# A change to a kernel

A Trainium2 kernel in raw Bass. Each change is traced through the code before it is run; then its result is given, and at the end why.

## The inputs

From the reference program:

~~~python
D_MODEL = 1024
BATCH = 1
SEQ = 256
DEPTH = 2
GRID_W = 64
CTX_LEN = 256
N_BRANCH = 4
WA = 256
CONF_K = 31
NA_HEADS = 4
NA_HEAD_DIM = 64
WB = NA_HEADS * NA_HEAD_DIM
NA_WIN_ROWS = 8
NA_WIN_COLS = 16
ATTN_SCALE = NA_HEAD_DIM ** -0.5
WC = 256
SC_K = 3
WD = 256
HY_ORDER = 2
HY_SHORT_K = 3
HY_PE_BANDS = 16
HY_PE_DIM = 1 + 2 * HY_PE_BANDS
HY_FILT_HID = 64
HY_FAST_DECAY = 0.3
HY_SLOW_DECAY = 1.5
HY_DECAY_TARGET = 1e-2
D_FF = 2816
N_MOD = 9
LN_EPS = 1e-5
ALPHA = (2 * DEPTH) ** 0.25
BETA = (8 * DEPTH) ** -0.25
OFF_A = 0
OFF_Q = OFF_A + 2 * WA
OFF_K = OFF_Q + WB
OFF_V = OFF_K + WB
OFF_SB = OFF_V + WB
OFF_SC = OFF_SB + WC
OFF_SX = OFF_SC + WC
OFF_HV = OFF_SX + WC
OFF_G = OFF_HV + (1 + HY_ORDER) * WD
P_IN = OFF_G + N_BRANCH * D_MODEL
kernel_name = 'hybrid_conv_na_hyena_diffusion_block'
~~~

## The kernel

This version passes the check below. Parts that the changes do not touch are left out, as marked.

~~~python
import math
from contextlib import ExitStack
import numpy as np
import concourse.bass as bass
from concourse import mybir
F32 = mybir.dt.float32
F32R = mybir.dt.float32r
ACT = mybir.ActivationFunctionType
ALU = mybir.AluOpType
AX = mybir.AxisListType
P = 128
D = 1024
KD = D // P
SEQ = 256
TOK = 2 * SEQ
DEPTH = 2
# ... lines 17 to 21 left out
WB = 256
# ... lines 23 to 28 left out
GRID_W = 64
# ... lines 30 to 33 left out
ORDER = 2
PE_DIM = 33
FH = 64
LN_EPS = 1e-5
ALPHA = (2 * DEPTH) ** 0.25
TWO_PI = 2.0 * math.pi
PI_HI = 6.28125
PI_LO = TWO_PI - PI_HI
PI_IN = 3.1415925
ROUND = 1.5 * 2.0 ** 23
P_IN = 6912
M_G = 22
VROW = {"b_mod": (0, 0), "b_in": (0, 72),
# ... lines 47 to 49 left out
NG = 3
# ... lines 51 to 55 left out
MOD_FIRST = 16
def plan():
# ... lines 58 to 68 left out
    for l in range(DEPTH):
# ... lines 70 to 73 left out
        for m in range(KD):
            proj.add(u + 5 * m + 2)
        u += 5 * KD
        at["wout", l] = u
        u += KD
        ffn(2 * l + 1)
# ... lines 80 to 85 stand in the diff
    mains = [("a", 0, 0), ("g", 0, 1), ("a", 1, 2), ("g", 1, 3)]
    return [x for i, w in enumerate(mains) for x in ([("m", i, i)] if nmod else []) + [w]]
# ... lines 88 to 105 left out
def win_tokens(l, m):
    return TOK if l < DEPTH - 1 or 6 <= m < 10 else SEQ
def build(nc, a, out):
    ctx = ExitStack()
    with ctx:
        def sb(name, shape, dt=F32):
            return ctx.enter_context(nc.sbuf_tensor(name, shape, dt))
        def sem(name):
# ... lines 114 to 119 stand in the diff
            pass
        Uh = sb("Uh", [P, KD, TOK], F32R)
        Ul = sb("Ul", [P, KD, TOK], F32R)
        with nc.sbuf_tensor("MWORK", [P, 2, KD, P], F32) as mraw:
            pass
        Bh = sb("Bh", [P, 4, BT, TOK], F32R)
        Bl = sb("Bl", [P, 4, BT, TOK], F32R)
        mwh = [Bh[:, 2 + s, :, :].rearrange("p i (k c) -> p (i k) c", c=P) for s in range(2)]
        mwl = [Bl[:, s, :, :].rearrange("p i (k c) -> p (i k) c", c=P) for s in range(2)]
# ... lines 129 to 131 left out
        spec = sb("spec", [P, DEPTH, 2, 2, ORDER, WB])
        dft = sb("dft", [P, 4, 2, SEQ])
# ... lines 134 to 139 left out
        modrow = sb("modrow", [4, 4, P])
# ... lines 141 to 143 left out
        E = sb("E", [P, 5248])
# ... lines 145 to 149 left out
        sq = [E[:, 3072:3584], E[:, 3584:4096]]
# ... lines 151 to 172 left out
        hprod = [E[:, 4096 + 512 * i:4608 + 512 * i] for i in range(2)]
        xrow = Yf.rearrange("p (t n) -> p t n", t=4)
        vrow = Wk[:, 0:768].rearrange("p (l g c) -> p l g c", l=DEPTH, g=NG)
        crow = Wk[0:16, 768:896]
        decay = Wk[:, 1024:2048].rearrange("p (t r c) -> p t r c", t=2, r=2)
        zT = Wk[0:PE_DIM, 2048:2304]
        fw1 = Wk[0:PE_DIM, 2304:2304 + 2 * FH].rearrange("p (l c) -> p l c", l=2)
        fw2 = Wk[0:FH, 2432:2432 + 2 * FH].rearrange("p (l c) -> p l c", l=2)
        fw3 = Wk[0:FH, 2560:4608].rearrange("p (l c) -> p l c", l=2)
# ... lines 182 to 190 stand in the diff
        nmax = small[:, 16:18]
        psumr = small[:, 18:20]
        prec = small[:, 20:22]
        ident, invD, invB, ones = (mats[:, i, :] for i in range(4))
        bank = [ctx.enter_context(nc.psum_tensor(f"bank{i}", [P, 512], F32)) for i in range(8)]
        def col(l, name, i=0, rows=slice(0, P)):
            g, r = VROW[name]
# ... lines 198 to 208 stand in the diff
        unit_done = sem("unit_done")
        zero_done = sem("zero_done")
# ... lines 211 to 215 left out
        x_turned = sem("x_turned")
        x_tile = sem("x_tile")
        sq_tile = sem("sq_tile")
        acc_step = sem("acc_step")
# ... lines 220 to 232 left out
        mrow_done = sem("mrow_done")
        mcol_mm = sem("mcol_mm")
# ... lines 235 to 242 left out
        f_mm = sem("f_mm")
        f_v = sem("f_v")
        f_a = sem("f_a")
# ... lines 246 to 275 left out
        hy_f = sem("hy_f")
# ... lines 277 to 295 left out
        NLN = 6 * DEPTH
        V_TILES = (2, 5)
# ... lines 298 to 308 stand in the diff
        NCV = 8
# ... lines 310 to 317 left out
        def _(sp):
            def unit(u, k, it, per, srcs):
                sp.wait_ge(lo_done, FREE_LO + 2 * (u - 1) + it * (2 * per))
                sp.nop(nofuse=True)
                for lo, n, src in srcs:
# ... lines 323 to 331 stand in the diff
            def mod_src(q, it, step, i):
                l = q // MODT
                return rows(a["w_mod"][l], (q % MODT + i) * P + it * step * P)
            def xload():
# ... lines 336 to 348 stand in the diff
                    sp.wait_ge(unit_done, AT["wout", 0])
                j0 = 0
                for c, n in enumerate(CHUNKS):
                    u0, q0 = AT["in", f, c], MODQ["in", f, c]
                    body = body_in(MOD_IN[f][c])
                    with sp.Fori(0, n // 2) as it:
                        for kind, x, i in body:
                            if kind == "m":
                                mod_unit(q0, it, 4, x)
                            else:
                                src = rows(a["ffn_w_in"][l, s],
# ... lines 360 to 371 left out
            def mixer(l):
# ... lines 373 to 378 left out
                for r in range(ROWS):
                    for h in range(HEADS):
                        off = ((l * HEADS + h) * RPB_R + WIN_ROWS - 1 - r) * RPB_C + WIN_COLS - 1 - (GRID_W - 1)
                        src = bass.AP(tensor=rpb.tensor, offset=rpb.offset + off,
# ... lines 383 to 400 left out
            for l in range(DEPTH):
# ... lines 402 to 404 left out
            for t in range(2):
                sp.wait_ge(o_copy, 2 * (t + 1))
                sp.dma_start(out[0, t * P:(t + 1) * P, :], xrow[:, t, :]).then_inc(s_out, 16)
            sp.wait_ge(s_out, 32)
        @block.gpsimd
# ... lines 410 to 447 stand in the diff
                T = lnt(n)
                for k in range(KD if with_x or n == 0 else KSUM):
                    src = sq[k % 2] if with_x or n == 0 else Y[:, k, :]
                    base = n_acc
                    if with_x:
                        pool.wait_ge(resid, 8 * (n // 2) + k + 1)
                        if k == 0:
                            pool.tensor_copy(acc1[:, 0:T], X[:, k, 0:T]).then_inc(acc_step, 1)
                        else:
                            pool.wait_ge(acc_step, base - 1)
# ... lines 458 to 468 left out
            def masks(l):
# ... lines 470 to 472 left out
                for q in range(2):
                    for half in range(2):
                        rows = slice(GRID_W * half, GRID_W * half + GRID_W)
# ... lines 476 to 488 left out
            def apply_mod(n):
                T = lnt(n)
                pool.wait_ge(nmr_cp, n // 2 + 1)
                for k in range(KD):
                    pool.wait_ge(t_mul, 8 * n + k + 1)
                    pool.tensor_tensor(Y[:, k, 0:T], Y[:, k, 0:T], nmr_all[:, 0:T],
                                       ALU.subtract).then_inc(t_sub, 1)
            sum_sq(0, False)
            apply_mod(0)
            for l in range(DEPTH):
                for sub in range(3):
# ... lines 500 to 503 left out
                        apply_mod(n + 1)
                    if sub == 0:
# ... lines 506 to 511 stand in the diff
                if u >= 2:
                    act.wait_ge(unit_done, u - 1 + it * per)
                for h in range(2):
                    k = slice(h * KD // 2, (h + 1) * KD // 2)
                    nc.scalar.activation(wh[u % 2][:, k, :], raw[u % 2][:, k, :], ACT.Copy).then_inc(hi_done, 1)
            def nxt(u, it=0, per=0):
# ... lines 518 to 530 stand in the diff
            act.wait_ge(turned, 1)
            nc.scalar.activation(cs, bank[2][:, 0:16], ACT.Silu).then_inc(cols_done, 1)
# ... lines 533 to 562 stand in the diff
                T = lnt(n)
                rows = slice(0, T // 4)
                act.wait_ge(stat_mm, 2 * n + 1)
                nc.scalar.activation(var[rows], bank[0][rows, 0:P], ACT.Square).then_inc(stat_cp, 1)
                act.wait_ge(stat_v, 5 * n + 2)
                nc.scalar.activation(var[rows], var[rows], ACT.Sqrt).then_inc(stat_sd, 1)
                if n % 2 == 0:
                    act.wait_ge(stat_all, 2 * n + 2)
                    nc.scalar.activation(nmr_all[:, 0:T], bank[3][:, 0:T], ACT.Copy).then_inc(nmr_cp, 1)
# ... lines 572 to 618 left out
            def ffn(f):
                l, s = f // 2, f % 2
                n = 6 * l + (1 if s == 0 else 5)
                for c, nj in enumerate(CHUNKS):
# ... lines 623 to 653 left out
                    if c < len(CHUNKS) - 1:
                        with act.Fori(0, 2) as it:
                            out_body(it, False)
# ... lines 657 to 675 stand in the diff
                S = streams(l)
                T = S * SEQ
                u0 = AT["win", l]
                for i, m in enumerate(WIN_ORDER):
# ... lines 680 to 682 left out
                    b = col(l, "b_in", m)
                    src = bank[i % 4]
# ... lines 685 to 726 left out
                for i in range(BT):
                    act.wait_ge(c_v, 8 * l + 6 + 2 * i)
                    nc.scalar.activation(cacc[:, i, 0:T], cacc[:, i, 0:T], ACT.Silu, bias=col(l, "conf_be", i),
                                         scale=col(l, "conf_g", i)).then_inc(c_silu, 1)
# ... lines 731 to 772 left out
                with act.Fori(0, KD // 2) as it:
                    for d in range(2):
                        for i, b in enumerate((0, 1, None, 2, 3)):
# ... lines 776 to 781 left out
                            nc.scalar.activation(
                                tt[b % 2][:, 0:T], bank[4 + b][:, 0:T], ACT.Sigmoid,
                                bias=vec[:, l, 0, bass.ds(it * 2 + VROW["b_in"][1] + M_G + KD * b + d, 1)])\
                                .then_inc(sig_done, 1)
                        act.wait_ge(mix_step, mix_at(l, d) + 7 + it * 14)
                        nc.scalar.activation(Uh[:, bass.ds(it * 2 + d, 1), 0:T].rearrange("p o t -> p (o t)"),
                                             acc1[:, 0:T], ACT.Copy).then_inc(m_hi, 1)
                u0 = AT["wout", l]
                for m in range(KD):
# ... lines 791 to 797 stand in the diff
                for sub in range(3):
# ... lines 799 to 803 left out
                    if n in (3, 5):
                        for i in range(2):
                            mhi(MODQ["in", n // 2, 0] + i)
# ... lines 807 to 811 left out
            for i in range(4):
                act.wait_ge(o_turn, i + 1)
                nc.scalar.activation(xrow[:, i // 2, (i % 2) * 512:(i % 2 + 1) * 512], bank[4 + i][:],
                                     ACT.Copy).then_inc(o_copy, 1)
        @block.vector
        def _(dve):
            V = nc.vector
            def lo(u, it=0, per=0):
                for h in range(2):
                    k = slice(h * KD // 2, (h + 1) * KD // 2)
                    dve.wait_ge(hi_done, 2 * u + 1 + h + it * (2 * per))
                    V.tensor_tensor(wl[u % 2][:, k, :], raw[u % 2][:, k, :], wh[u % 2][:, k, :].bitcast(F32),
                                    ALU.subtract).then_inc(lo_done, 1)
            def mlo(q, it=0, step=0):
# ... lines 826 to 831 stand in the diff
            def mod_cols(q0, it, step, nbody, nm):
                dve.wait_ge(mcol_mm, nbody + 1 + it)
                V.tensor_tensor(modv[:, bass.ds(it * step + q0, nm), :],
                                bank[7][:, 0:2 * nm].rearrange("p (i s) -> p i s", s=2),
                                bmod2[:, bass.ds(it * step + q0, nm), :], ALU.add).then_inc(mod_done, 1)
# ... lines 837 to 842 left out
            dve.wait_ge(s4hi, 2)
# ... lines 844 to 851 stand in the diff
                for s in range(2):
# ... lines 853 to 855 left out
            for l in range(DEPTH):
                v = bmod2[:, l * MODT:(l + 1) * MODT, :].rearrange("p (i k) s -> p i (k s)", i=3)
                V.tensor_scalar(v[:, :, 16:32], v[:, :, 16:32], 1.0, None, ALU.add).then_inc(cols_fix, 1)
                for r in (0, 24):
# ... lines 860 to 898 stand in the diff
                            dve.wait_ge(f_v, c)
                            V.tensor_tensor(filt[:, o, :, :], bank[2 + o][:].rearrange("p (r c) -> p r c", r=2),
                                            decay[:, t, :, :], ALU.mult).then_inc(f_v, 1)
                            c += 1
                            dve.wait_ge(f_v, c)
                            V.tensor_tensor(hp[:, t, o, :], filt[:, o, 0, :], filt[:, o, 1, :],
                                            ALU.add).then_inc(f_v, 1)
# ... lines 906 to 921 stand in the diff
                if n in (0, 3, 9):
# ... lines 923 to 928 left out
                V.tensor_tensor(var[part], bank[1][part, 0:P], var[part], ALU.subtract).then_inc(stat_v, 1)
                dve.wait_ge(stat_v, 5 * n + 1)
                V.tensor_scalar(var[part], var[part], 0.0, eps, ALU.max, ALU.add).then_inc(stat_v, 1)
# ... lines 932 to 955 left out
            def apply_mod(n):
# ... lines 957 to 963 left out
                for k in range(KD):
# ... lines 965 to 967 left out
                    if k - 1 in V_TILES:
                        dve.wait_ge(t_sub, 8 * n + k)
                        for s in range(T // SEQ):
                            t = slice(s * SEQ, (s + 1) * SEQ)
                            q = l * MODT + 24 * i + k - 1
# ... lines 973 to 980 stand in the diff
                dve.wait_ge(silu_done, J + 1 + it * 2)
                V.tensor_tensor(sq[x][:, 0:T], tt[x][:, 0:T], bank[2 * x][:, 0:T],
                                ALU.mult).then_inc(prod_done, 1)
                dve.wait_ge(u_hi, J + 1 + it * 2)
                V.tensor_tensor(Ul[:, bass.ds(it * 2 + x, 1), 0:T].rearrange("p o t -> p (o t)"),
                                sq[x][:, 0:T],
                                Uh[:, bass.ds(it * 2 + x, 1), 0:T].rearrange("p o t -> p (o t)").bitcast(F32),
                                ALU.subtract).then_inc(u_lo, 1)
# ... lines 989 to 1004 left out
                    V.tensor_scalar(tt[m % 2][:, 0:T], bank[4 + m % 2][:, 0:T], col(l, "b_out", m), None,
                                    ALU.add).then_inc(out_evac, 1)
# ... lines 1007 to 1069 left out
            def mixer(l):
                S = streams(l)
# ... lines 1072 to 1088 left out
                            V.tensor_scalar(dst, src, w, col(l, "conf_b", i), ALU.mult, ALU.add).then_inc(ctap, 1)
# ... lines 1090 to 1102 left out
                            V.tensor_scalar(dst, src, w, col(l, "hs_b", i), ALU.mult, ALU.add).then_inc(htap, 1)
# ... lines 1104 to 1243 left out
                with dve.Fori(0, KD // 2) as it:
                    for d in range(2):
                        base = mix_at(l, d)
                        for i, b in enumerate((0, 1, None, 2, 3)):
                            u = u0 + 5 * d + i
                            nxt(u, it, 10)
                            for b in {2: (0, 1), 3: (2,), 4: (3,)}.get(i, ()):
# ... lines 1251 to 1260 left out
                                V.tensor_tensor(acc1[:, 0:T], acc1[:, 0:T], acc2[:, 0:T],
                                                ALU.add).then_inc(mix_step, 1)
                        dve.wait_ge(m_hi, 8 * l + d + 1 + it * 2)
                        V.tensor_tensor(Ul[:, bass.ds(it * 2 + d, 1), 0:T].rearrange("p o t -> p (o t)"),
                                        acc1[:, 0:T],
                                        Uh[:, bass.ds(it * 2 + d, 1), 0:T].rearrange("p o t -> p (o t)").bitcast(F32),
                                        ALU.subtract).then_inc(m_lo, 1)
                set_gate(n, modbase(2 * l + 1, "in", 0))
                u0 = AT["wout", l]
# ... lines 1270 to 1276 stand in the diff
                for sub in range(3):
                    n = 6 * l + 2 * sub + 1
# ... lines 1279 to 1291 left out
        def _(pe):
            T_ = nc.tensor
# ... lines 1294 to 1300 left out
            def mod_unit(q, x, it=0, step=0):
                pe.wait_ge(mlo_done, q + 1 + it * step)
                o = bank[6][0:4, x * P:(x + 1) * P]
                for k in range(KD):
                    T_.matmul(o, S4[:, k, :], mwh[q % 2][:, k, :], start=(k == 0), stop=False)
                    i = T_.matmul(o, S4[:, k, :], mwl[q % 2][:, k, :], start=False, stop=(k == KD - 1))
                i.then_inc(munit_done, 1)
            def mod_turn(nbody, nm, it=0):
                pe.wait_ge(mrow_done, nbody + 1 + it)
                if nbody:
                    pe.wait_ge(mod_done, nbody + it)
                for x in range(nm):
                    i = T_.matmul(bank[7][:, 2 * x:2 * x + 2], modrow[:, x, :], sel[:], start=True, stop=True)
# ... lines 1314 to 1348 stand in the diff
                            if t:
# ... lines 1350 to 1366 stand in the diff
                                  start=first, stop=last)
                return m
            def to_all(n):
                T = lnt(n)
                for i in range(2):
                    pe.wait_ge(stat_v, 5 * n + 4 + i)
                    T_.matmul(bank[2 + i][:, 0:T], ones, rows_of[:, i, 0:T], start=True, stop=True)\
                        .then_inc(stat_all, 1)
# ... lines 1375 to 1381 stand in the diff
                m.then_inc(stat_mm, 1)
                if n:
                    for k in range(KSUM, KD):
                        pe.wait_ge(sq_tile, 8 * n + k + 1)
                        mean_of(1, Y[:, k, :], T, k == KSUM, False)
                pe.wait_ge(acc_step, acc_at(n // 2))
# ... lines 1388 to 1446 left out
            def mixer(l):
                S = streams(l)
# ... lines 1449 to 1589 left out
                for m in range(KD):
                    pe.wait_ge(out_evac, FREE + ev + m - 1)
                    for k in range(KD):
                        split_in(u0 + m, k)
# ... lines 1594 to 1601 stand in the diff
                    if sub == 1:
# ... lines 1603 to 1614 left out
def _tables():
# ... lines 1616 to 1624 left out
    dft = np.stack([np.cos(ang), np.sin(ang), np.cos(ang).T / SEQ, np.sin(ang).T / SEQ])
    dft = dft.reshape(4, 2, P, SEQ).transpose(2, 0, 1, 3).astype(f32)
# ... lines 1627 to 1632 left out
    decay = np.stack([dec, back], 1).reshape(2, P, 2, WB).transpose(1, 0, 2, 3)
    bands = np.linspace(1e-4, 15, 16, dtype=f32)
    a = (f32(2.0 * math.pi / SEQ) * tf[:, None]) * bands[None, :]
    zT = np.concatenate([t_norm[:, None], np.cos(a), -np.sin(a)], -1).astype(f32).T
# ... lines 1637 to 1653 left out
~~~

## The check

Each version is built for the chip and then run in the instruction-level simulator with its race detector on. The run must end, and the outputs must be finite and agree with the reference within bounds. A version can fail by a data race, a semaphore race, a deadlock, NaN or inf, wrong values, a read of memory that it has not written, or a refusal by the build. The simulator fills memory that was never written with NaN and refuses most reads of bytes that still belong to an earlier tile.

## Change 1, to the kernel above

~~~diff
--- before.py
+++ after.py
@@ -80,6 +80,12 @@
     assert q == DEPTH * MODT
     return at, modq, proj, u
 AT, MODQ, PROJ, UNITS = plan()
+SETUP = (("m", 0), ("m", 1), ("m", 2), ("m", 3), ("r", 0), ("x",), ("t", 0), ("f", 0, 1), ("m", 4), ("f", 0, 2),
+         ("m", 5), ("m", 6), ("f", 0, 3), ("m", 7), ("r", 1), ("f", 0, 4), ("t", 1), ("m", 8), ("f", 0, 5), ("m", 9),
+         ("f", 0, 6), ("m", 10), ("f", 1, 1), ("m", 11), ("r", 2), ("f", 1, 2), ("t", 2), ("m", 12), ("m", 13),
+         ("f", 1, 3), ("m", 14), ("m", 15), ("r", 3), ("f", 1, 4), ("t", 3))
+FIRST_SLOTS = 8
+N_CONST, N_VEC = 5, 19
 def landed(u):
     return 16 * (u // 2 + 1) + 48 * sum(1 for x in PROJ if x % 2 == u % 2 and x <= u)
 def body_in(nmod):
@@ -114,6 +120,8 @@
             return ctx.enter_context(nc.semaphore(name))
         X = sb("X", [P, KD, TOK])
         Y = sb("Y", [P, KD, TOK])
+        with nc.sbuf_tensor("HWORK", [P, FIRST_SLOTS, KD, P], F32) as mfirst:
+            pass
         Hh = sb("Hh", [P, KD, TOK], F32R)
         Hl = sb("Hl", [P, KD, TOK], F32R)
         with nc.sbuf_tensor("UWORK", [P, 2 * KD * TOK], F32) as Wk:
@@ -182,9 +190,9 @@
         farg = Wk[0:FH, 4608:4864]
         fk = Wk[0:FH, 4864:5120]
         fh = Wk[0:FH, 5120:5376]
-        filt = Wk[:, 5376:6400].rearrange("p (o r c) -> p o r c", o=ORDER, r=2)
-        hp = E[:, 0:1024].rearrange("p (t o c) -> p t o c", t=2, o=ORDER)
-        hm = E[:, 1024:2048].rearrange("p (t o c) -> p t o c", t=2, o=ORDER)
+        filt = E[:, 0:1024].rearrange("p (o r c) -> p o r c", o=ORDER, r=2)
+        hp = Wk[:, 5376:6400].rearrange("p (t o c) -> p t o c", t=2, o=ORDER)
+        hm = Wk[:, 6400:7424].rearrange("p (t o c) -> p t o c", t=2, o=ORDER)
         hsq = E[:, 2048:4096].rearrange("p (r t n) -> p r t n", r=2, t=2)
         fn = E[:, 4096:4608]
         cs = small[:, 0:16]
@@ -198,11 +206,13 @@
             return vec[rows, l, g, r + i:r + i + 1]
         s_c = sem("s_c")
         s_const = sem("s_const")
+        s_vec = sem("s_vec")
         s_xin = sem("s_xin")
         w_landed = [sem(f"w_landed{s}") for s in range(2)]
         hi_done = sem("hi_done")
         lo_done = sem("lo_done")
         m_landed = [sem(f"m_landed{s}") for s in range(2)]
+        mfirst_landed = [sem(f"mfirst_landed{s}") for s in range(FIRST_SLOTS)]
         mhi_done = sem("mhi_done")
         mlo_done = sem("mlo_done")
         munit_done = sem("munit_done")
@@ -298,11 +308,13 @@
         def hfull_at(n, k):
             return sum((KD - len(V_TILES)) * (lnt(x) // SEQ) for x in range(0, n, 2)) + \
                 sum(lnt(n) // SEQ for x in range(k + 1) if x not in V_TILES)
+        def spec_bank(l, i, f):
+            return 4 + f if i == 0 or l == DEPTH - 1 else f
         KSUM = KD - 2
         def acc_at(i):
             return KD + i * (2 * KD + KSUM)
         FS = 6
-        FV = 2 * FS + 12 + 2 + 4
+        FV = 2 * FS + 12 + 4 + 4
         FM = 2 + 4 + 1 + 4
         NHT = 18
         NST = 2 + 6 + 2
@@ -323,9 +335,8 @@
                     sp.dma_start(raw[u % 2][:, lo:lo + n, :], src).then_inc(w_landed[u % 2], 16)
             def mod_unit(q, it, step, i):
                 n = q + i
-                if n >= 2:
-                    sp.wait_ge(mlo_done, n - 1 + it * step)
-                    sp.nop(nofuse=True)
+                sp.wait_ge(mlo_done, n - 1 + it * step)
+                sp.nop(nofuse=True)
                 sp.dma_start(mraw[:, n % 2, :, :], mod_src(q, it, step, i)).then_inc(m_landed[n % 2], 16)
             def rows(w, c0):
                 return w.rearrange("(k p) n -> p k n", p=P)[:, :, bass.ds(c0, P)]
@@ -336,13 +347,13 @@
                 for t in range(2):
                     sp.dma_start(xrow[:, t, :], a["x"][0, t * P:(t + 1) * P, :]).then_inc(s_xin, 16)
                     sp.dma_start(xrow[:, 2 + t, :], a["ctx"][0, t * P:(t + 1) * P, :]).then_inc(s_xin, 16)
-            for i in range(4):
-                mod_unit(0, 0, 0, i)
-                if i == 1:
+            for q in range(MOD_FIRST):
+                if q >= FIRST_SLOTS:
+                    sp.wait_ge(mlo_done, q - FIRST_SLOTS + 1)
+                sp.dma_start(mfirst[:, q % FIRST_SLOTS, :, :], rows(a["w_mod"][0], q * P))\
+                    .then_inc(mfirst_landed[q % FIRST_SLOTS], 16)
+                if q == 1:
                     xload()
-            with sp.Fori(0, MOD_FIRST // 4 - 1) as it:
-                for i in range(4):
-                    mod_unit(4, it, 4, i)
             def ffn(f):
                 l, s = f // 2, f % 2
                 if f in (1, 2):
@@ -410,38 +421,14 @@
         def _(pool):
             pool.memset(Wk[:, 0:1024], 0.0).then_inc(zero_done, 1)
             pool.wait_ge(zero_done, 1)
-            def vload(l, name, src):
-                g, r = VROW[name]
-                n, w = src.shape
-                pool.dma_start(vrow[r:r + n, l, g, 0:w], src).then_inc(s_const, 16)
             pool.dma_start(crow[0:8, :], a["c"].rearrange("b (k p) -> (b k) p", p=P)).then_inc(s_c, 16)
             pool.dma_start(crow[8:16, :], a["c_ctx"].rearrange("(k p) -> k p", p=P)).then_inc(s_c, 16)
             pool.dma_start(mats[:], a["k_mats"]).then_inc(s_c, 16)
+            pool.dma_start(zT, a["k_zT"]).then_inc(s_const, 16)
             pool.dma_start(sel[:], a["k_sel"]).then_inc(s_const, 16)
+            pool.dma_start(decay, a["k_decay"]).then_inc(s_const, 16)
+            pool.dma_start(dft[:], a["k_dft"]).then_inc(s_const, 16)
             pool.dma_start(flip[:], a["k_flip"]).then_inc(s_const, 16)
-            pool.dma_start(dft[:], a["k_dft"]).then_inc(s_const, 16)
-            pool.dma_start(decay, a["k_decay"]).then_inc(s_const, 16)
-            pool.dma_start(zT, a["k_zT"]).then_inc(s_const, 16)
-            for l in range(DEPTH):
-                vload(l, "b_mod", a["b_mod"][l].rearrange("(k p) -> k p", p=P))
-                vload(l, "b_in", a["b_in"][l].rearrange("(k p) -> k p", p=P))
-                vload(l, "ln_g", a["post_ln_g"][l].rearrange("i (k p) -> (i k) p", p=P))
-                vload(l, "ln_b", a["post_ln_b"][l].rearrange("i (k p) -> (i k) p", p=P))
-                vload(l, "conf_w", a["conf_dw_w"][l].rearrange("i (k p) -> (i k) p", p=P))
-                vload(l, "sc_w", a["sc_conv_w"][l].rearrange("i (k p) -> (i k) p", p=P))
-                vload(l, "conf_b", a["conf_dw_b"][l].rearrange("(k p) -> k p", p=P))
-                vload(l, "conf_g", a["conf_ln_g"][l].rearrange("(k p) -> k p", p=P))
-                vload(l, "conf_be", a["conf_ln_b"][l].rearrange("(k p) -> k p", p=P))
-                vload(l, "hy_bias", a["hy_bias"][l].rearrange("i (k p) -> (i k) p", p=P))
-                vload(l, "hs_w", a["hy_sconv_w"][l].rearrange("i (k p) -> (i k) p", p=P))
-                vload(l, "hs_b", a["hy_sconv_b"][l].rearrange("(k p) -> k p", p=P))
-                vload(l, "b_out", a["b_out"][l].rearrange("(k p) -> k p", p=P))
-                vload(l, "hy_b1", a["hy_b1"][l:l + 1])
-                vload(l, "hy_b2", a["hy_b2"][l:l + 1])
-                vload(l, "hy_f", a["hy_freq"][l])
-                pool.dma_start(fw1[:, l, :], a["hy_w1"][l]).then_inc(s_const, 16)
-                pool.dma_start(fw2[:, l, :], a["hy_w2"][l]).then_inc(s_const, 16)
-                pool.dma_start(fw3[:, l, :], a["hy_w3"][l]).then_inc(s_const, 16)
             n_acc = 0
             def sum_sq(n, with_x):
                 nonlocal n_acc
@@ -506,6 +493,30 @@
                         masks(l)
         @block.scalar
         def _(act):
+            def vload(name, src):
+                g, r = VROW[name]
+                n, _, w = src.shape
+                act.dma_start(vrow[r:r + n, :, g, 0:w], src).then_inc(s_vec, 16)
+            act.wait_ge(zero_done, 1)
+            vload("b_mod", a["b_mod"].rearrange("l (k p) -> k l p", p=P))
+            vload("b_in", a["b_in"].rearrange("l (k p) -> k l p", p=P))
+            vload("ln_g", a["post_ln_g"].rearrange("l i (k p) -> (i k) l p", p=P))
+            vload("ln_b", a["post_ln_b"].rearrange("l i (k p) -> (i k) l p", p=P))
+            vload("conf_w", a["conf_dw_w"].rearrange("l i (k p) -> (i k) l p", p=P))
+            vload("sc_w", a["sc_conv_w"].rearrange("l i (k p) -> (i k) l p", p=P))
+            vload("conf_b", a["conf_dw_b"].rearrange("l (k p) -> k l p", p=P))
+            vload("conf_g", a["conf_ln_g"].rearrange("l (k p) -> k l p", p=P))
+            vload("conf_be", a["conf_ln_b"].rearrange("l (k p) -> k l p", p=P))
+            vload("hy_bias", a["hy_bias"].rearrange("l i (k p) -> (i k) l p", p=P))
+            vload("hs_w", a["hy_sconv_w"].rearrange("l i (k p) -> (i k) l p", p=P))
+            vload("hs_b", a["hy_sconv_b"].rearrange("l (k p) -> k l p", p=P))
+            vload("b_out", a["b_out"].rearrange("l (k p) -> k l p", p=P))
+            vload("hy_b1", a["hy_b1"].rearrange("(o l) p -> o l p", o=1))
+            vload("hy_b2", a["hy_b2"].rearrange("(o l) p -> o l p", o=1))
+            vload("hy_f", a["hy_freq"].rearrange("l i p -> i l p"))
+            act.dma_start(fw1, a["hy_w1"].rearrange("l k c -> k l c")).then_inc(s_vec, 16)
+            act.dma_start(fw2, a["hy_w2"].rearrange("l k c -> k l c")).then_inc(s_vec, 16)
+            act.dma_start(fw3, a["hy_w3"].rearrange("l k c -> k l c")).then_inc(s_vec, 16)
             def hi(u, it=0, per=0):
                 step = landed(u + per) - landed(u) if per else 0
                 act.wait_ge(w_landed[u % 2], landed(u) + it * step)
@@ -518,13 +529,19 @@
                 if per or u + 2 < UNITS:
                     hi(u + 2, it, per)
             def mhi(q, it=0, step=0):
-                act.wait_ge(m_landed[q % 2], 16 * (q // 2 + 1) + it * (8 * step))
+                act.wait_ge(m_landed[q % 2], 16 * ((q - MOD_FIRST) // 2 + 1) + it * (8 * step))
+                act.wait_ge(munit_done, q - 1 + it * step)
+                nc.scalar.activation(mwh[q % 2], mraw[:, q % 2, :, :], ACT.Copy).then_inc(mhi_done, 1)
+            def mhi_first(q):
+                act.wait_ge(mfirst_landed[q % FIRST_SLOTS], 16 * (q // FIRST_SLOTS + 1))
                 if q >= 2:
-                    act.wait_ge(munit_done, q - 1 + it * step)
-                nc.scalar.activation(mwh[q % 2], mraw[:, q % 2, :, :], ACT.Copy).then_inc(mhi_done, 1)
+                    act.wait_ge(munit_done, q - 1)
+                nc.scalar.activation(mwh[q % 2], mfirst[:, q % FIRST_SLOTS, :, :], ACT.Copy)\
+                    .then_inc(mhi_done, 1)
             def rows_out(q, n_prev, it, step, nm):
                 act.wait_ge(munit_done, q + 1 + it * step)
-                act.wait_ge(mcol_mm, n_prev + it)
+                if n_prev:
+                    act.wait_ge(mcol_mm, n_prev + it)
                 nc.scalar.activation(modrow[:, 0:nm, :],
                                      bank[6][0:4, 0:nm * P].rearrange("p (i c) -> p i c", i=nm),
                                      ACT.Copy).then_inc(mrow_done, 1)
@@ -533,30 +550,47 @@
             act.wait_ge(cols_done, 1)
             for s in range(2):
                 nc.scalar.activation(S4[:, :, 2 * s], cs[:, 8 * s:8 * s + 8], ACT.Copy).then_inc(s4hi, 1)
-            mhi(0)
-            mhi(1)
+            mhi_first(0)
+            mhi_first(1)
             act.wait_ge(turned, 3)
             for l in range(DEPTH):
                 nc.scalar.activation(vec[:, l, :, :], bank[l][:, 0:NG * P].rearrange("p (g c) -> p g c", g=NG),
                                      ACT.Copy).then_inc(cols_done, 1)
-            for i in range(4):
-                mhi(i + 2)
-            act.wait_ge(munit_done, 4)
-            nc.scalar.activation(modrow[:, 0:4, :], bank[6][0:4, :].rearrange("p (i c) -> p i c", i=4),
-                                 ACT.Copy).then_inc(mrow_done, 1)
-            for k in range(KD):
-                act.wait_ge(x_turned, k + 1)
-                nc.scalar.activation(X[:, k, :], bank[4 + k % 2][:], ACT.Copy, scale=ALPHA).then_inc(x_tile, 1)
-                act.wait_ge(x_tile, k + 1)
-                if k >= 2:
-                    act.wait_ge(acc_step, k - 1)
-                nc.scalar.activation(sq[k % 2][:], X[:, k, :], ACT.Square).then_inc(sq_tile, 1)
-            with act.Fori(0, MOD_FIRST // 4 - 1) as it:
-                for i in range(4):
-                    mhi(6 + i, it, 4)
-                rows_out(7, 1, it, 4, 4)
+            def turn_x():
+                for k in range(KD):
+                    act.wait_ge(x_turned, k + 1)
+                    nc.scalar.activation(X[:, k, :], bank[4 + k % 2][:], ACT.Copy, scale=ALPHA).then_inc(x_tile, 1)
+                    act.wait_ge(x_tile, k + 1)
+                    if k >= 2:
+                        act.wait_ge(acc_step, k - 1)
+                    nc.scalar.activation(sq[k % 2][:], X[:, k, :], ACT.Square).then_inc(sq_tile, 1)
+            def filters(l, step):
+                if step <= 2:
+                    act.wait_ge(f_v, FV * l + FS * step)
+                    nc.scalar.activation(fh, farg, ACT.Sin).then_inc(f_a, 1)
+                elif step == 3:
+                    act.wait_ge(acc_step, KD)
+                    act.wait_ge(f_v, FV * l + 2 * FS + 12)
+                    nc.scalar.activation(hsq[:, 0, :, :], hp.rearrange("p t o c -> p t (o c)"), ACT.Square)\
+                        .then_inc(f_a, 1)
+                    nc.scalar.activation(hsq[:, 1, :, :], hm.rearrange("p t o c -> p t (o c)"), ACT.Square)\
+                        .then_inc(f_a, 1)
+                elif step == 4:
+                    act.wait_ge(f_v, FV * l + 2 * FS + 15)
+                    nc.scalar.activation(fn, fn, ACT.Sqrt).then_inc(f_a, 1)
+            for what, *x in SETUP:
+                if what == "m" and x[0] + 2 < MOD_FIRST:
+                    mhi_first(x[0] + 2)
+                elif what == "r":
+                    rows_out(4 * x[0] + 3, x[0], 0, 0, 4)
+                elif what == "x":
+                    turn_x()
+                elif what == "f":
+                    filters(*x)
             hi(0)
             hi(1)
+            for q in range(2):
+                mhi(MOD_FIRST + q)
             n_x = KD
             n_acc = KD
             def stats(n):
@@ -657,19 +691,6 @@
                     else:
                         for it in range(2):
                             out_body(it, True)
-            def filters():
-                act.wait_ge(acc_step, KD)
-                for l in range(DEPTH):
-                    for i in range(2):
-                        act.wait_ge(f_v, FV * l + FS * (i + 1))
-                        nc.scalar.activation(fh, farg, ACT.Sin).then_inc(f_a, 1)
-                    act.wait_ge(f_v, FV * l + 2 * FS + 12)
-                    nc.scalar.activation(hsq[:, 0, :, :], hp.rearrange("p t o c -> p t (o c)"), ACT.Square)\
-                        .then_inc(f_a, 1)
-                    nc.scalar.activation(hsq[:, 1, :, :], hm.rearrange("p t o c -> p t (o c)"), ACT.Square)\
-                        .then_inc(f_a, 1)
-                    act.wait_ge(f_v, FV * l + 2 * FS + 13)
-                    nc.scalar.activation(fn, fn, ACT.Sqrt).then_inc(f_a, 1)
             def branch_hi(l, b, src, S):
                 nc.scalar.activation(Bh[:, b, :, 0:S * SEQ], src[:, :, 0:S * SEQ], ACT.Copy).then_inc(b_hi, 1)
             def mixer(l):
@@ -791,7 +812,6 @@
                     act.wait_ge(unit_done, u0 + m + 1)
                     nxt(u0 + m)
                     tail(6 * l + 3, m)
-            filters()
             stats(0)
             apply_mod(0)
             for l in range(DEPTH):
@@ -826,6 +846,10 @@
                 dve.wait_ge(mhi_done, q + 1 + it * step)
                 V.tensor_tensor(mwl[q % 2], mraw[:, q % 2, :, :], mwh[q % 2].bitcast(F32),
                                 ALU.subtract).then_inc(mlo_done, 1)
+            def mlo_first(q):
+                dve.wait_ge(mhi_done, q + 1)
+                V.tensor_tensor(mwl[q % 2], mfirst[:, q % FIRST_SLOTS, :, :], mwh[q % 2].bitcast(F32),
+                                ALU.subtract).then_inc(mlo_done, 1)
             def nxt(u, it=0, per=0):
                 if per or u + 2 < UNITS:
                     lo(u + 2, it, per)
@@ -844,8 +868,8 @@
             for s in range(2):
                 V.tensor_tensor(S4[:, :, 2 * s + 1], cs[:, 8 * s:8 * s + 8], S4[:, :, 2 * s].bitcast(F32),
                                 ALU.subtract).then_inc(s4lo, 1)
-            mlo(0)
-            mlo(1)
+            mlo_first(0)
+            mlo_first(1)
             dve.wait_ge(cols_done, 3)
             nfix = 0
             for l in range(DEPTH):
@@ -860,39 +884,29 @@
                     w = vec[:, l, 1, r:r + (24 if l < DEPTH - 1 else 16)]
                     V.tensor_scalar(w, w, ALPHA, None, ALU.mult).then_inc(cols_fix, 1)
                 nfix += 3
-            for i in range(4):
-                mlo(i + 2)
             dve.wait_ge(cols_fix, nfix)
-            mod_cols(0, 0, 0, 0, 4)
-            with dve.Fori(0, MOD_FIRST // 4 - 1) as it:
-                for i in range(4):
-                    mlo(6 + i, it, 4)
-                mod_cols(4, it, 4, 1, 4)
-            lo(0)
-            lo(1)
-            def filters():
-                for l in range(DEPTH):
-                    B = FV * l
-                    def sine_arg(i):
-                        b = col(l, ("hy_b1", "hy_b2")[i], 0, slice(0, FH))
-                        fr = col(l, "hy_f", i, slice(0, FH))
-                        dve.wait_ge(f_mm, FM * l + i + 1)
-                        c = B + FS * i
-                        V.tensor_scalar(farg, bank[i][0:FH, 0:SEQ], b, fr, ALU.add, ALU.mult).then_inc(f_v, 1)
-                        dve.wait_ge(f_v, c + 1)
-                        V.tensor_scalar(fk, farg, 1.0 / TWO_PI, ROUND, ALU.mult, ALU.add).then_inc(f_v, 1)
-                        dve.wait_ge(f_v, c + 2)
-                        V.tensor_scalar(fk, fk, ROUND, -PI_HI, ALU.subtract, ALU.mult).then_inc(f_v, 1)
-                        dve.wait_ge(f_v, c + 3)
-                        V.tensor_tensor(farg, farg, fk, ALU.add).then_inc(f_v, 1)
-                        dve.wait_ge(f_v, c + 4)
-                        V.scalar_tensor_tensor(out=farg, in0=fk, scalar=PI_LO / PI_HI, in1=farg, op0=ALU.mult,
-                                               op1=ALU.add).then_inc(f_v, 1)
-                        dve.wait_ge(f_v, c + 5)
-                        V.tensor_scalar(farg, farg, PI_IN, -PI_IN, ALU.min, ALU.max).then_inc(f_v, 1)
-                    sine_arg(0)
-                    sine_arg(1)
-                    c = B + 2 * FS
+            def sine_arg(l, i):
+                b = col(l, ("hy_b1", "hy_b2")[i], 0, slice(0, FH))
+                fr = col(l, "hy_f", i, slice(0, FH))
+                dve.wait_ge(f_mm, FM * l + i + 1)
+                c = FV * l + FS * i
+                V.tensor_scalar(farg, bank[i][0:FH, 0:SEQ], b, fr, ALU.add, ALU.mult).then_inc(f_v, 1)
+                dve.wait_ge(f_v, c + 1)
+                V.tensor_scalar(fk, farg, 1.0 / TWO_PI, ROUND, ALU.mult, ALU.add).then_inc(f_v, 1)
+                dve.wait_ge(f_v, c + 2)
+                V.tensor_scalar(fk, fk, ROUND, -PI_HI, ALU.subtract, ALU.mult).then_inc(f_v, 1)
+                dve.wait_ge(f_v, c + 3)
+                V.tensor_tensor(farg, farg, fk, ALU.add).then_inc(f_v, 1)
+                dve.wait_ge(f_v, c + 4)
+                V.scalar_tensor_tensor(out=farg, in0=fk, scalar=PI_LO / PI_HI, in1=farg, op0=ALU.mult,
+                                       op1=ALU.add).then_inc(f_v, 1)
+                dve.wait_ge(f_v, c + 5)
+                V.tensor_scalar(farg, farg, PI_IN, -PI_IN, ALU.min, ALU.max).then_inc(f_v, 1)
+            def filters(l, step):
+                c = FV * l + 2 * FS
+                if step <= 2:
+                    sine_arg(l, step - 1)
+                elif step == 3:
                     for t in range(2):
                         for o in range(ORDER):
                             dve.wait_ge(f_mm, FM * l + 2 + 2 * t + o + 1)
@@ -906,16 +920,34 @@
                             V.tensor_tensor(hm[:, t, o, :], filt[:, o, 0, :], filt[:, o, 1, :],
                                             ALU.subtract).then_inc(f_v, 1)
                             c += 2
+                elif step == 4:
+                    c += 12
+                    dve.wait_ge(f_a, 5 * l + 4)
+                    V.tensor_tensor(hsq[:, 0, :, :], hsq[:, 0, :, :], hsq[:, 1, :, :], ALU.add).then_inc(f_v, 1)
+                    dve.wait_ge(f_v, c + 1)
+                    V.tensor_tensor(hsq[:, 0, 0, :], hsq[:, 0, 0, :], hsq[:, 0, 1, :], ALU.add).then_inc(f_v, 1)
                     dve.wait_ge(f_mm, FM * l + 7)
-                    V.tensor_scalar(fn, bank[4][:], 0.5, 1e-6, ALU.mult, ALU.add).then_inc(f_v, 1)
+                    V.tensor_scalar(fn, bank[1][:], 0.5, 1e-6, ALU.mult, ALU.add).then_inc(f_v, 1)
                     dve.wait_ge(f_a, 5 * (l + 1))
                     V.reciprocal(fn, fn).then_inc(f_v, 1)
-                    dve.wait_ge(f_v, B + 2 * FS + 14)
-                    for r in range(2):
-                        for f in range(2):
-                            dve.wait_ge(f_mm, FM * l + 8 + 2 * r + f)
-                            V.tensor_tensor(spec[:, l, r, f, :, :].rearrange("p o c -> p (o c)"),
-                                            bank[2 * r + f][:], fn, ALU.mult).then_inc(f_v, 1)
+                    dve.wait_ge(f_v, c + 4)
+                else:
+                    i = step - 5
+                    for f in range(2):
+                        dve.wait_ge(f_mm, FM * l + 8 + 2 * i + f)
+                        V.tensor_tensor(spec[:, l, i, f, :, :].rearrange("p o c -> p (o c)"),
+                                        bank[spec_bank(l, i, f)][:], fn, ALU.mult).then_inc(f_v, 1)
+            for what, *x in SETUP:
+                if what == "m" and x[0] + 2 < MOD_FIRST:
+                    mlo_first(x[0] + 2)
+                elif what == "t":
+                    mod_cols(4 * x[0], 0, 0, x[0], 4)
+                elif what == "f":
+                    filters(*x)
+            lo(0)
+            lo(1)
+            for q in range(2):
+                mlo(MOD_FIRST + q)
             def stats(n):
                 part = slice(0, lnt(n) // 4)
                 eps = LN_EPS if n % 2 else LN_EPS * ALPHA * ALPHA
@@ -973,8 +1005,12 @@
                             h = V.tensor_scalar(Y[:, k - 1, t], Y[:, k - 1, t], modv[:, q + 8, s:s + 1],
                                                 modv[:, q, s:s + 1], ALU.mult, ALU.add)
                         h.then_inc(h_fullv, 1)
+                    if n == 0 and k == 4:
+                        filters(DEPTH - 1, 5)
                 for k in range(KD - 3, KD):
                     low(k)
+                if n == 0:
+                    filters(DEPTH - 1, 6)
             def hidden(f, c, x, it):
                 T = ffn_tok(f)
                 J = f * JF + sum(CHUNKS[:c]) + x
@@ -1270,7 +1306,6 @@
                 for m in range(KD):
                     nxt(u0 + m)
                     tail(n, m, u0 + m, None)
-            filters()
             stats(0)
             apply_mod(0)
             for l in range(DEPTH):
@@ -1314,35 +1349,32 @@
                 i.then_inc(mcol_mm, 1)
             pe.wait_ge(s_c, 48)
             T_.transpose(bank[2][:, 0:16], crow, ident[0:16, 0:16]).then_inc(turned, 1)
-            pe.wait_ge(s_const, 16 * (5 + DEPTH * 19))
+            pe.wait_ge(s_vec, 16 * N_VEC)
+            pe.wait_ge(s_const, 16 * N_CONST)
             for l in range(DEPTH):
                 for g in range(NG):
                     i = T_.transpose(bank[l][:, g * P:(g + 1) * P], vrow[:, l, g, :], ident)
                 i.then_inc(turned, 1)
             pe.wait_ge(s4hi, 2)
             pe.wait_ge(s4lo, 2)
-            for x in range(4):
-                mod_unit(x, x)
-            pe.wait_ge(s_xin, 64)
-            for k in range(KD):
-                if k >= 2:
-                    pe.wait_ge(x_tile, k - 1)
-                for t in range(4):
-                    i = T_.transpose(bank[4 + k % 2][:, t * P:(t + 1) * P], xrow[:, t, k * P:(k + 1) * P], ident)
-                i.then_inc(x_turned, 1)
-            mod_turn(0, 4)
-            with pe.Fori(0, MOD_FIRST // 4 - 1) as it:
-                for x in range(4):
-                    mod_unit(4 + x, x, it, 4)
-                mod_turn(1, 4, it)
-            def filters():
-                for l in range(DEPTH):
+            def turn_x():
+                pe.wait_ge(s_xin, 64)
+                for k in range(KD):
+                    if k >= 2:
+                        pe.wait_ge(x_tile, k - 1)
+                    for t in range(4):
+                        i = T_.transpose(bank[4 + k % 2][:, t * P:(t + 1) * P], xrow[:, t, k * P:(k + 1) * P], ident)
+                    i.then_inc(x_turned, 1)
+            def filters(l, step):
+                if step == 1:
                     pe.wait_ge(cols_fix, 10)
                     if l:
                         pe.wait_ge(f_v, FV * l)
                     T_.matmul(bank[0][0:FH, 0:SEQ], fw1[:, l, :], zT, start=True, stop=True).then_inc(f_mm, 1)
+                elif step == 2:
                     pe.wait_ge(f_a, 5 * l + 1)
                     T_.matmul(bank[1][0:FH, 0:SEQ], fw2[:, l, :], fh, start=True, stop=True).then_inc(f_mm, 1)
+                elif step == 3:
                     pe.wait_ge(f_a, 5 * l + 2)
                     for t in range(2):
                         for o in range(ORDER):
@@ -1350,17 +1382,28 @@
                                 pe.wait_ge(f_v, FV * l + 2 * FS + 3 * o + 1)
                             T_.matmul(bank[2 + o][:], fh[:, t * P:(t + 1) * P], fw3[:, l, o * 512:(o + 1) * 512],
                                       start=True, stop=True).then_inc(f_mm, 1)
-                    pe.wait_ge(f_a, 5 * l + 4)
-                    for i in range(4):
-                        m = T_.matmul(bank[4][:], ones, hsq[:, i // 2, i % 2, :], start=(i == 0), stop=(i == 3))
-                    m.then_inc(f_mm, 1)
-                    for r, h in ((0, hp), (1, hm)):
-                        for f in range(2):
-                            for t in range(2):
-                                m = T_.matmul(bank[2 * r + f][:], dft[:, r, t, f * P:(f + 1) * P],
-                                              h[:, t, :, :].rearrange("p o c -> p (o c)"),
-                                              start=(t == 0), stop=(t == 1))
-                            m.then_inc(f_mm, 1)
+                elif step == 4:
+                    pe.wait_ge(f_v, FV * l + 2 * FS + 14)
+                    T_.matmul(bank[1][:], ones, hsq[:, 0, 0, :], start=True, stop=True).then_inc(f_mm, 1)
+                else:
+                    i = step - 5
+                    if i and l == DEPTH - 1:
+                        pe.wait_ge(f_v, FV * l + FV - 2)
+                    for f in range(2):
+                        for t in range(2):
+                            m = T_.matmul(bank[spec_bank(l, i, f)][:], dft[:, i, t, f * P:(f + 1) * P],
+                                          (hp, hm)[i][:, t, :, :].rearrange("p o c -> p (o c)"),
+                                          start=(t == 0), stop=(t == 1))
+                        m.then_inc(f_mm, 1)
+            for what, *x in SETUP:
+                if what == "m":
+                    mod_unit(x[0], x[0] % 4)
+                elif what == "t":
+                    mod_turn(x[0], 4)
+                elif what == "x":
+                    turn_x()
+                elif what == "f":
+                    filters(*x)
             def mean_of(b, x, T, first, last):
                 for j in range(T // P):
                     m = T_.matmul(bank[b][32 * j:32 * j + 32, 0:P], invD[:, 0:32], x[:, j * P:(j + 1) * P],
@@ -1375,7 +1418,7 @@
             def stats_direct(n):
                 T = lnt(n)
                 if n == 0:
-                    pe.wait_ge(f_v, FV * DEPTH)
+                    pe.wait_ge(f_v, FV * DEPTH - 5)
                 for k in range(KD):
                     pe.wait_ge(x_tile, 8 * (n // 2) + k + 1)
                     m = mean_of(0, X[:, k, :], T, k == 0, k == KD - 1)
@@ -1594,8 +1637,9 @@
                         mm = split3(bank[4 + m % 2][:, 0:T], k, (u0 + m) % 2, Uh[:, k, 0:T], Ul[:, k, 0:T],
                                     k == 0, k == KD - 1)
                     mm.then_inc(unit_done, 1)
-            filters()
             stats_direct(0)
+            filters(DEPTH - 1, 5)
+            filters(DEPTH - 1, 6)
             for l in range(DEPTH):
                 for sub in range(3):
                     n = 6 * l + 2 * sub + 1
~~~

### Trace

1. The hunks in order.
   - `SETUP`, `FIRST_SLOTS = 8`, `N_CONST, N_VEC = 5, 19` are new.
   - `mfirst` is a raw tensor of 8 slots x 8 x 128 fp32 that is closed at once, so it overlays `Hh`/`Hl`.
   - `filt` moves to E[0:1024], `hp` and `hm` to Wk[5376:7424].
   - `s_vec` and eight `mfirst_landed` semaphores are new. `spec_bank` is new. FV goes from 12+12+2+4 to 12+12+4+4 = 32.
   - SP: the first 16 mod units load into `mfirst`. `mod_unit` always waits.
   - Pool: the vector loads leave, and five constants stay. ACT: it issues 19 loads on `s_vec`.
   - ACT, DVE and PE: the setup runs by the `SETUP` list. The last spectra (layer 1, steps 5 and 6) run after `stats_direct(0)` and inside DVE `apply_mod(0)`.
   - `stats_direct(0)` waits for FV*DEPTH - 5.

2. Space. `mfirst` needs 8*8*128*4 = 32768 bytes per partition. `Hh` and `Hl` are 8*512*4 = 16384 each, 32768 in sum. The overlay ends exactly where `Hl` ends, and UWORK follows, so nothing grows past it.

3. Is `mfirst` free of the H writers? H is first written in `apply_mod(0)` and its low parts, later on the ACT and DVE queues than `mhi_first(15)` and `mlo_first(15)`. DVE reads slot 7 in `mlo_first(15)`; DVE then signals `lo_done` and `mlo_done`. An ACT write of H follows DVE's `apply_mod` products, which follow that read in DVE order with semaphores, such as `stat_v`, between. The order holds.

4. The SP loop. q = 8 waits `mlo_done >= 1`, which is unit 0 done by DVE; ACT's read of slot 0 came earlier through `mhi_done`. q = 15 waits for 8. Each slot semaphore receives 16 twice; the second increment is issued after the wait for the first is passed. ACT waits 16*(q//8+1). Later `mod_unit` for n = 16 waits `mlo_done >= 15`. MWORK is overlaid too: `mraw` lies on `Bh`'s start, as before. `mhi(16)` waits 16*((16-16)//2+1) = 16 on `m_landed[0]`, which now starts with unit 16. For q = 18 it waits 32. This agrees.

5. Vector loads. Pool's memset covers Wk[:, 0:1024], and `vrow` is Wk[:, 0:768]. ACT waits `zero_done >= 1` before it issues. `fw1`, `fw2`, `fw3` lie at 2304:4608, outside the memset. The count of loads is 16 `vload` + 3 = 19 = `N_VEC`; the constants are zT, sel, decay, dft, flip = 5. PE waits for both full totals, 304 and 80. `fw1` is a [33, 2, 64] view and its source `l k c -> k l c` has the same shape. `hy_freq` as `l i p -> i l p` gives (2, 2, 64), and `vrow[r:r+2, :, g, 0:64]` is (2, 2, 64). `hy_b1` rearranges as `(o l) p -> o l p` to (1, 2, 64). Shapes agree.

6. Is `decay` written before it is read by DVE? DVE reads it after `f_mm`, which follows PE's `s_const` wait. `sel` is read by PE after the same wait. `xrow` is on `Yf`, loaded early by SP as before.

7. The `SETUP` order on PE: m0..m3, r0 (nothing on PE), x, t0, f(0,1), m4, and so on. `mod_unit(4, 0)` writes bank 6 at x = 0; it needs ACT's `rows_out(3..)` read done. PE's `mod_turn(0, 4)` waits `mrow_done >= 1`, before m4. For t1: r1 precedes, `mod_turn(1,4)` waits `mrow_done >= 2` and `mod_done >= 1`. m8 follows t1, m12 follows t2, and t3 ends. Bank 6 is safe in every trip, and t3's wait for `mrow_done >= 4` covers m12..m15.

8. ACT's `rows_out(q, n_prev)`: r0 waits `munit_done >= 4`; r1 waits 8 and `mcol_mm >= 1`, so `modrow` is free. The ACT list: at "m 0" it does `mhi_first(2)`, which waits `munit_done >= 1`, from PE m0. At "m 3" it does `mhi_first(5)`, which waits `munit_done >= 4`, all before r0. PE m4 comes after x and t0, and m3 needs only unit 3's low part. DVE runs `mlo_first(2..5)` likewise. No cycle. At f(0,1) ACT waits `f_v >= 6`; DVE gets there after its "t 0" and its `sine_arg(0,0)`; PE's step 1 precedes. DVE's order for t0, f(0,1), m4 matches PE's.

9. Bank conflicts. bank 0 and bank 1 were the transposes of `vrow`, read by ACT before `cols_done` 3; PE step 1 waits `cols_fix >= 10`. The modulation uses banks 6 and 7, `turn_x` uses 4 and 5, filters use 0 to 3. Step 2's bank 1 in layer 0: read by DVE in `sine_arg(0,1)`. Step 4 writes bank 1 after `f_v >= 12+14`, after that read. Step 3 writes banks 2 and 3; bank 2 held the first `cs` transpose, read by ACT. Each is covered by the semaphore chain.

10. Layer 0 step 5: `spec_bank(0, 0, f)` = 4, 5. Bank 4 and 5 were last read by ACT in `turn_x`, k = 6 and 7. PE in f(0,5) has passed `f_v >= 26` at step 4, which needs DVE's wait `f_a >= 4`, and ACT's step 3 increments come after `turn_x`. Step 6, i = 1, l = 0: banks 0 and 1. Bank 1 holds the norm, read by DVE as `fn`, f_v 27. Does PE wait for it? `if i and l == DEPTH - 1` excludes l = 0, and f(0,6) on PE has m9 and t1, m8 before it.

11. The order between DVE's read of bank 1 in step 4 and PE's write in f(0,6). PE between: f(0,4), t1, m8, f(0,5), m9, f(0,6). DVE in list order: f(0,4) includes the `fn` read, then t1 `mod_cols`, then m8 gives `mlo_first(10)`, f(0,5), m9 gives `mlo_first(11)`. PE's m8 waits `mlo_done >= 9`, already done at "m 6". PE's m9 waits `mlo_done >= 10`, issued by DVE at "m 7", before f(0,4).

12. Can another wait close it? PE's `mod_turn(1, 4)` waits `mrow_done >= 2` (ACT's r1, before f(0,4) on ACT) and `mod_done >= 1` (DVE's t0). Neither follows the norm read. PE's own steps 5 and 6 for l = 0 carry no wait.

13. Size of the window. After its norm matmul, PE runs four transposes, 16 matmuls of m8, step 5's four 512-column matmuls, and m9's 16. DVE needs only the `f_mm` signal, then one 512-column op. In time DVE would be ahead, yet no semaphore carries it to PE.

14. Does m8 or m9 carry it through ACT? m9's `mlo_first(9)` was at DVE's "m 7", before f(0,4), confirmed. PE's m10 is after f(0,6). So the bank 1 write by `filters(0, 6)` f = 1 is unordered with DVE's read of bank 1. Step 6 for l = 1 does have a wait, `f_v >= 64 - 2 = 62`.

15. Other places, briefly. f(1,1) waits `f_v >= 32`, so all layer 0 spectra are read. `stats_direct(0)` waits 64-5 = 59: layer 1's f_v after `fn` from bank 1 is 32+24+3 = 59, so banks 0 and 1 are free. Layer 1 spectra go to banks 4 and 5 on step 5; step 6 reuses 4 and 5 after f_v 62. `Wk` above 5376 holding `hp`/`hm` must outlive `apply_mod(0)`; PE reads them before the layers begin on its queue.

16. The forecast. A run should end with right numbers, but the race detector looks for an ordering edge, and none is printed between DVE's `V.tensor_scalar(fn, bank[1][:], ...)` in layer 0 and PE's `T_.matmul(bank[spec_bank(0, 1, 1)]...)`. PE's setup waits are all in the printed lines. A data race on PSUM bank 1 is the first failure expected.

Verdict before the run: it fails with a data race (chance of passing: 14 in 100).

### Result

The version failed with a data race.

~~~text
PsumBankConflict: PSUM bank conflict (core 0): PE WRITE(bank1) and the earlier DVE READ(bank1) both use PSUM bank 1, partitions 0-31, and nothing orders them: the earlier instruction is DVE instruction #56 and engine PE is only synchronized with DVE instructions through #55.
Prior Instruction I-6285 : DVE TensorScalarPtr wait:S[f_mm]>=7 out=[dt.float32@E_set+4096:[[5248, 128], [1, 512]]] in=[dt.float32@bank1_set:[[512, 128], [1, 512]], 0.5, 0.000001] op0=AluOpType.mult reverse0=False op1=AluOpType.add reverse1=False apply_transpose=False is_tensor_scalar_addr=False is_scalar_tensor_tensor=False is_tensor_tensor_scan=False negate_second_output=False  update:S[f_v]++1
Current Instruction I-10913 :  PE Matmult out=[dt.float32@bank1_set:[[512, 128], [1, 512]]] in=[dt.float32@UWORK_set+6400:[[8192, 128], [1, 512]], dt.float32@dft_set+640:[[2048, 128], [1, 128]]] start_tensor_calc=True stop_tensor_calc=False tile_size=(128, 128) tile_position=(0, 0) 
~~~

## Trying a fix

Step 14 found it. I-6285, `f_mm` >= 7, is layer 0's `fn` read of bank 1. I-10913 reads `hm` (UWORK+6400) and dft+640, so it is step 6, f = 1. PE knows DVE through #55, `f_v` 26; the missing wait is 27.

~~~diff
--- before.py
+++ after.py
@@ -1390,4 +1390,6 @@
                     if i and l == DEPTH - 1:
                         pe.wait_ge(f_v, FV * l + FV - 2)
+                    elif i:
+                        pe.wait_ge(f_v, FV * l + 2 * FS + 15)
                     for f in range(2):
                         for t in range(2):
~~~

In layer 0, `f_v` 27 is the increment of the bank 1 read itself, so the step 6 matmuls follow it. DVE reaches it after `f_mm` 7, which PE gave in step 4, so no cycle forms. Counts and space are unchanged, and the other printed bank reuses have waits. The remaining risk is a hidden second fault: `fn` now stays live through `stats(0)` and `apply_mod(0)`, beside E views in left-out lines. Chance of passing: 80 in 100.

The patched version passed the check.

The run confirms that waiting for `f_v` 27 removes the fault, and nothing further was reported; it was not run on a chip. The patch cures it. The wait stands before the loop over `f`, so the f = 0 matmuls into bank 0 also wait, though only bank 1 needs it. The remark "beside E views in left-out lines" was a guess, and no fault came of it.

## Why change 1 failed

The rule is that TensorE's write into a bank and quadrant must be ordered after the last read in that bank and quadrant. A wait for that read's increment, or for a later one that follows it, gives the order; a wait for an increment raised before the read does not. Before the change the norm went to `bank[4]` and a layer's spectra to `bank[2 * r + f]`, banks 0 to 3, so the two never met within a layer; layer 1 started after `FV * l`. The change put the norm and one of layer 0's step 6 spectra both in bank 1.

The Trainium skill's PSUM page says a TensorE write and a VectorE read in one bank and quadrant at the same time raise a hardware error. Whether they overlap depends on timing: many matmuls lie between, and a chip was not run, so harm there is possible but unsettled.

The trace in hindsight. The forecast of a data race was right, and for the right cause. Steps 10 to 14 decided it, and the run bears them out.

Step 9 is false in "filters use 0 to 3": `spec_bank(0, 0, f)` gives 4 and 5, as step 10 then states. Step 13's "four transposes" are the four `T_.matmul` calls with `sel` that `mod_turn(1, 4)` issues into `bank[7]`. Neither touches the finding.

Step 3's order for `Hh`, step 5's shape of `hy_freq` and step 15's life of `hp` and `hm` rest partly on left-out lines. Step 13's "In time DVE would be ahead" is a guess that no run on a chip tested. The patched version adds only a wait and passed, so the check found no fault in those places.

To carry over. When a change moves a result into a PSUM bank that a later matmul reuses, find the semaphore value that the last reader itself raises, and check that TensorE waits for that value or a later one, or is ordered after the read through another engine, in every layer and not only the last.
